# A change to a kernel

A Trainium2 kernel in Tile for eight cores. Each change is traced through the code before it is run; then its result is given, and at the end why.

## The inputs

From the reference program:

~~~python
D_MODEL = 1024
BATCH = 1
SEQ = 1024
DEPTH = 1
MEM_TOKENS = 256
N_MEM_HEADS = 4
DH_MEM = 128
MEM_WIDTH = N_MEM_HEADS * DH_MEM
N_DIFF_HEADS = 8
DH_DIFF = 64
DIFF_Q_WIDTH = N_DIFF_HEADS * 2 * DH_DIFF
DIFF_V_WIDTH = N_DIFF_HEADS * 2 * DH_DIFF
Q_BLOCK = 128
POOL_WINDOWS = (2, 4, 8, 16)
POOL_GROUPS = len(POOL_WINDOWS)
POOL_GROUP_WIDTH = 128
POOL_WIDTH = POOL_GROUPS * POOL_GROUP_WIDTH
N_BRANCHES = 3
IN_COLS = 2 * DIFF_Q_WIDTH + DIFF_V_WIDTH + POOL_WIDTH + MEM_WIDTH + N_BRANCHES * D_MODEL
D_FF = 2816
CONV_WIDTH = 3
NORM_EPS = 1e-6
kernel_name = "hybrid_diffattn_pool_memxattn_convffn"
_drawn_inputs = setup_float32
def setup_float32(seed: int = 0) -> dict:
    key = jax.random.key(0)
    ks = jax.random.split(key, 24)
    def nrm(k, shape, scale):
        return jax.random.normal(k, shape, jnp.float32) * scale
    def gain(k, n):
        return 1.0 + nrm(k, (DEPTH, n), 0.05)
    return {
        "x": nrm(ks[0], (BATCH, SEQ, D_MODEL), 1.0),
        "mem": nrm(ks[1], (BATCH, MEM_TOKENS, D_MODEL), 1.0),
        "norm_mix_pre": gain(ks[2], D_MODEL),
        "w_in": nrm(ks[3], (DEPTH, D_MODEL, IN_COLS), D_MODEL ** -0.5),
        "lambda_q1": nrm(ks[4], (DEPTH, DH_DIFF), 0.1),
        "lambda_k1": nrm(ks[5], (DEPTH, DH_DIFF), 0.1),
        "lambda_q2": nrm(ks[6], (DEPTH, DH_DIFF), 0.1),
        "lambda_k2": nrm(ks[7], (DEPTH, DH_DIFF), 0.1),
        "subln_g": gain(ks[8], 2 * DH_DIFF),
        "w_attn_branch": nrm(ks[9], (DEPTH, DIFF_V_WIDTH, D_MODEL), DIFF_V_WIDTH ** -0.5),
        "pool_w": nrm(ks[10], (DEPTH, POOL_GROUPS, POOL_GROUP_WIDTH, POOL_GROUP_WIDTH), POOL_GROUP_WIDTH ** -0.5),
        "pool_scale": gain(ks[11], POOL_WIDTH),
        "w_pool_branch": nrm(ks[12], (DEPTH, POOL_WIDTH, D_MODEL), POOL_WIDTH ** -0.5),
        "norm_mem": gain(ks[13], D_MODEL),
        "w_mem_kv": nrm(ks[14], (DEPTH, D_MODEL, 2 * MEM_WIDTH), D_MODEL ** -0.5),
        "w_mem_branch": nrm(ks[15], (DEPTH, MEM_WIDTH, D_MODEL), MEM_WIDTH ** -0.5),
        "w_out": nrm(ks[16], (DEPTH, D_MODEL, D_MODEL), D_MODEL ** -0.5),
        "norm_mix_post": gain(ks[17], D_MODEL),
        "norm_ffn_pre": gain(ks[18], D_MODEL),
        "w_up": nrm(ks[19], (DEPTH, D_MODEL, 2 * D_FF), D_MODEL ** -0.5),
        "conv_w": nrm(ks[20], (DEPTH, CONV_WIDTH, 2 * D_FF), CONV_WIDTH ** -0.5),
        "conv_b": nrm(ks[21], (DEPTH, 2 * D_FF), 0.02),
        "w_down": nrm(ks[22], (DEPTH, D_FF, D_MODEL), D_FF ** -0.5),
        "norm_ffn_post": gain(ks[23], D_MODEL),
    }
def setup_float32(seed=0):
    import zlib
    import numpy as np
    out = dict(_drawn_inputs(seed))
    spreads = {}
    factors = {'lambda_k1': 17.188,
     'lambda_q2': 20.771,
     'norm_mem': 8.0,
     'conv_b': 3.316,
     'subln_g': 8.0,
     'pool_scale': 8.0}
    for name, (base, spread) in spreads.items():
        noise = np.random.default_rng([zlib.crc32(name.encode()), seed]).standard_normal(out[name].shape)
        drawn = base * np.exp(spread * noise) if base else spread * noise
        out[name] = __import__('jax').numpy.asarray(drawn.astype(out[name].dtype))
    for name, factor in factors.items():
        out[name] = (out[name] * factor).astype(out[name].dtype)
    return out
def setup_inputs():
    return {k: jnp.asarray(v).astype(jnp.bfloat16) for k, v in setup_float32(0).items()}
~~~

## The kernel

This version passes the check below. Parts that the changes do not touch are left out, as marked.

~~~python
from concourse import bass, mybir
from concourse.masks import make_identity
BF = mybir.dt.bfloat16
F32 = mybir.dt.float32
ALU = mybir.AluOpType
ACTF = mybir.ActivationFunctionType
AX = mybir.AxisListType
S, D, EPS = 1024, 1024, 1e-6
KB = D // 128
PAD = 18
WIN = 146
HW = 130
SLOT = 196
DFF = 2816
NEG = -1.0e30
def input_shard_spec():
    return {}
def kernel(tc, ins, outs):
    nc = tc.nc
    pid = nc.partition_id()
    groups = [list(range(8))]
    DEP = mybir.DependencyInfo(mybir.DependencyClass.Sync, mybir.DependencyReason.DATA)
    ORD = mybir.DependencyInfo(mybir.DependencyClass.NoSync, mybir.DependencyReason.DATA)
    def after(b, a, info=DEP):
        tc.add_manual_dep(b.ins, a.ins.name, info, reason="kernel order")
# ... lines 26 to 34 left out
    V, A, G, T, SY = nc.vector, nc.scalar, nc.gpsimd, nc.tensor, nc.sync
    from contextlib import ExitStack
    with ExitStack() as st:
        cst = st.enter_context(tc.tile_pool(name="cst", bufs=1))
        wts = st.enter_context(tc.tile_pool(name="wts", bufs=9))
        sm = st.enter_context(tc.tile_pool(name="sm", bufs=4))
        psg = st.enter_context(tc.tile_pool(name="psg", bufs=2, space=bass.MemoryType.PSUM))
        psf = st.enter_context(tc.tile_pool(name="psf", bufs=1, space=bass.MemoryType.PSUM))
        psh = st.enter_context(tc.tile_pool(name="psh", bufs=1, space=bass.MemoryType.PSUM))
        p1 = ExitStack()
        ph1 = p1.enter_context(tc.tile_pool(name="ph1", bufs=1))
        pe = ExitStack()
        xst = pe.enter_context(tc.tile_pool(name="xst", bufs=1))
        wmk = ph1.tile([128, 2, KB, 128], BF, name="wmk")
        wmq = ph1.tile([128, KB, 128], BF, name="wmq")
        hGm = ph1.tile([128, 8, KB, 32], BF, name="hGm")
        memT = ph1.tile([128, KB, 256], BF, name="memT")
        qT = ph1.tile([128, S], BF, name="qT")
        kT = ph1.tile([128, S], BF, name="kT")
        v = ph1.tile([128, 8, 128], BF, name="v")
        bias = ph1.tile([128, 1024], F32, name="bias")
        ob = ph1.tile([128, 8, 128], BF, name="ob")
        kTm = ph1.tile([128, 256], BF, name="kTm")
        vm = ph1.tile([128, 2, 128], BF, name="vm")
        qTm = ph1.tile([128, 512], BF, name="qTm")
        Pm = ph1.tile([128, 4, 256], BF, name="Pm")
        PTm = ph1.tile([128, 2, 512], BF, name="PTm")
        wu_p = ph1.tile([128, KB, 512], BF, name="wu_p")
        hw = ph1.tile([128, KB, WIN], BF, name="hw")
        u = ph1.tile([128, 4, WIN], F32, name="u")
        cnt = ph1.tile([128, 32], F32, name="cnt")
        cnt0 = ph1.tile([128, 32], F32, name="cnt0")
        ic = ph1.tile([128, 4, HW], F32, name="ic")
        ic0 = ph1.tile([128, 4, 32], F32, name="ic0")
        pp = ph1.tile([128, 4, HW], BF, name="pp")
        wsum = [ph1.tile([128, 4, WIN], F32, name=f"ws{g}") for g in range(2)]
        ptm = ph1.tile([128, HW], F32, name="ptm")
        snd = ph1.tile([128, 8, SLOT], BF, name="snd")
        wg = ph1.tile([128, KB, 384], BF, name="wg")
        hG = [ph1.tile([128, 8, 4, 128], BF, name=f"hG{p}") for p in range(2)]
        snd2 = ph1.tile([128, 8, 3, HW], BF, name="snd2")
        mh = pid // 2
        half = pid % 2
        xo = cst.tile([128, D], BF, name="xo")
        SY.dma_start(out=xo[:], in_=x[bass.ds(pid * 128, 128), :])
        xm = cst.tile([64, D], BF, name="xm")
        gcA = cst.tile([16, 128], BF, name="gcA")
        V.memset(xm[:], 0.0)
        A.dma_start(out=gcA[0:8, :], in_=ins["norm_mix_pre"][0, :].rearrange("(b p) -> b p", p=128))
        A.dma_start(out=gcA[8:16, :], in_=ins["norm_mem"][0, :].rearrange("(b p) -> b p", p=128))
        SY.dma_start(out=xm[0:PAD, :], in_=x[bass.ds((pid * 128 + 1024 - PAD) % 1024, PAD), :])
        SY.dma_start(out=xm[32:64, :], in_=ins["mem"][0, bass.ds(pid * 32, 32), :])
        ident = cst.tile([128, 128], BF, name="ident")
        make_identity(nc, ident[:])
        mhalf = cst.tile([128, 1], F32, name="mhalf")
        G.memset(mhalf[:], -0.5)
        i8 = cst.tile([128, 8], F32, name="i8")
        G.iota(i8[:], pattern=[[1, 8]], base=0, channel_multiplier=0, allow_small_or_imprecise_dtypes=True)
        epst = cst.tile([128, 1], F32, name="epst")
        V.memset(epst[:], EPS)
        warm = sm.tile([128, 1], F32, name="warm")
        A.activation(warm[:], epst[:], ACTF.Exp)
        wqkv = xst.tile([128, 3, KB, 128], BF, name="wqkv")
        for j in range(3):
            SY.dma_start(out=wqkv[:, j], in_=w_in[:, :, bass.ds(pid * 128 + j * 1024, 128)])
        def rstd_col(ss, scale, name, eps=EPS):
            if eps is not None:
                a = sm.tile([128, 1], F32, name=name + "_a", tag="rs_a")
                G.tensor_scalar(a[:], ss, scale, eps, op0=ALU.mult, op1=ALU.add)
                ss = a[:]
            b = sm.tile([128, 1], F32, name=name + "_b", tag="rs_b")
            G.tensor_tensor(b[:], ss, mhalf[:], op=ALU.pow)
            return b
        hmask = cst.tile([128, 1], F32, name="hmask")
        V.tensor_scalar(hmask[:], i8[:, bass.ds(pid, 1)], 1.0, None, op0=ALU.min)
        gcp = cst.tile([128, 16], F32, name="gcp")
        tp = psh.tile([128, 1024], BF, name="tpva", tag="h")
        T.transpose(tp[:, 0:16], gcA[:], ident[0:16, 0:16])
        A.copy(gcp[:], tp[:, 0:16])
        jk = xn = xst.tile([128, D], BF, name="xn")
        ssa = sm.tile([128, 2], F32, name="ssa")
# ... lines 116 to 118 left out
        var = sm.tile([128, 1], F32, name="var")
        V.scalar_tensor_tensor(var[:], ssa[:, 0:1], 1.0 / D, ssa[:, 1:2], op0=ALU.mult, op1=ALU.add)
        rso = sm.tile([128, 1], F32, name="rso")
        G.tensor_tensor(rso[:], var[:], mhalf[:], op=ALU.pow)
        V.tensor_scalar(xn[:], xo[:], rso[:], None, op0=ALU.mult)
        tpx = psg.tile([128, KB, 128], BF, name="tpx", tag="g")
        for k in range(KB):
            T.transpose(tpx[:, k], xn[:, k * 128:(k + 1) * 128], ident[:])
        gx = gcp[:, 0:8].unsqueeze(2)
        gm = gcp[:, 8:16].unsqueeze(2)
        hs = [xst.tile([128, 4, 128], BF, name=f"hs{p}") for p in range(2)]
        hm_s = xst.tile([128, KB, 32], BF, name="hm_s")
        V.tensor_tensor(hs[0][:], tpx[:, 0:4], gx[:, 0:4].broadcast_to([128, 4, 128]), op=ALU.mult)
        for k in range(4, 8):
            last = A.activation(hs[1][:, k - 4], tpx[:, k], ACTF.Copy, scale=gcp[:, k:k + 1])
        ssm = sm.tile([64, 1], F32, name="ssm")
        jm = xmn = xst.tile([64, D], BF, name="xmn")
        z = V.tensor_tensor_reduce(jm[:], xm[:], xm[:], 1.0 / D, EPS, op0=ALU.mult, op1=ALU.add, accum_out=ssm[:])
        after(z, last)
        rsm = sm.tile([64, 1], F32, name="rsm")
        G.tensor_tensor(rsm[:], ssm[:], mhalf[0:64, :], op=ALU.pow)
        V.tensor_scalar(rsm[0:32, :], rsm[0:32, :], hmask[0:32, :], None, op0=ALU.mult)
        V.tensor_scalar(xmn[:], xm[:], rsm[:], None, op0=ALU.mult)
        tpm = psg.tile([128, KB, 64], BF, name="tpm", tag="g")
        for k in range(KB):
            T.transpose(tpm[:, k], xmn[:, k * 128:(k + 1) * 128], ident[0:64, 0:64])
        V.tensor_tensor(hm_s[:], tpm[:, :, 32:64], gm.broadcast_to([128, KB, 32]), op=ALU.mult)
        with tc.collective(replica_groups=groups, shared_outs=[hG[0][:], hG[1][:], hGm[:]], sems=3) as cc:
            for p, (dst, src) in enumerate(((hG[0], hs[0]), (hG[1], hs[1]), (hGm, hm_s))):
                cc.remote_dma_broadcast_einops(dst[:].rearrange("p r k t -> p r (k t)"), src[:].rearrange("p k t -> p (k t)"),
                                               remote_sem=cc.sems[p], repeat="R p f -> S p R f")
            for p, dst in enumerate((hG[0], hG[1], hGm)):
                cc.wait_inc(cc.sems[p], 16, acquire=[dst[:]])
            trig = cc.triggers[1]
        V.tensor_tensor(hw[:, :, 0:PAD], tpm[:, :, 0:PAD], gx.broadcast_to([128, KB, PAD]), op=ALU.mult)
        for p in range(2):
            V.tensor_copy(hw[:, 4 * p:4 * p + 4, PAD:WIN], hs[p][:])
        bulk = []
        def load(out, in_, first=None, cuts=1):
            n = out.shape[1]
            for c in range(cuts):
                a, b = n * c // cuts, n * (c + 1) // cuts
                d = SY.dma_start(out=out[:, a:b], in_=in_[:, a:b])
                if first is not None and c == 0:
                    after(d, first)
                if len(bulk) >= 4:
                    after(d, bulk[-4])
                bulk.append(d)
# ... lines 167 to 170 left out
        lamv = cst.tile([128, 4, 64], BF, name="lamv")
        for j, nm in enumerate(("lambda_q1", "lambda_k1", "lambda_q2", "lambda_k2")):
            after(SY.dma_start(out=lamv[:, j], in_=ins[nm][0:1, :].broadcast_to([128, 64])), trig)
        gcol = cst.tile([128, 128], BF, name="gcol")
        z = G.memset(gcol[:], 0.0)
        after(z, last)
        rows = {}
        r = 0
        for nm, src, n in (
            ("subln", ins["subln_g"][0, :], 1),
            ("mix_post", ins["norm_mix_post"][0, :], 8),
            ("ffn_pre", ins["norm_ffn_pre"][0, :], 8),
            ("pool_scale", ins["pool_scale"][0, :], 4),
            ("conv_b", ins["conv_b"][0, :], 44),
# ... lines 185 to 189 left out
        pw = cst.tile([128, 4, 128], BF, name="pw")
        load(pw[:], ins["pool_w"][0, :, :, :].rearrange("g c d -> c g d"))
        cwr = cst.tile([44, 3, 128], BF, name="cwr")
        after(SY.dma_start(out=cwr[:], in_=ins["conv_w"][0, :, :].rearrange("j (b p) -> b j p", p=128)), trig)
        rcv = cst.tile([128, 8, SLOT], BF, name="rcv")
        rcv2 = cst.tile([128, 24, HW], BF, name="rcv2")
        rcv2v = rcv2[:].rearrange("p (r j) f -> p r j f", r=8)
        slt = cst.tile([128, 8], F32, name="slt")
# ... lines 198 to 200 left out
        sl = cst.tile([128, 1], F32, name="sl")
# ... lines 202 to 210 left out
        ones = cst.tile([128, 128], BF, name="ones")
# ... lines 212 to 214 left out
        ps_s = pss.enter_context(tc.tile_pool(name="pss", bufs=2, space=bass.MemoryType.PSUM))
        pqk = [ps_s.tile([128, 1024], F32, name=f"pqk{j}", tag="S") for j in range(2)]
        for p in range(2):
            for j in range(2):
                for kk in range(4):
                    for hh in range(2):
                        T.matmul(pqk[j][:, hh * 512:(hh + 1) * 512].rearrange("p (r t) -> p r t", r=4),
                                 lhsT=wqkv[:, j, 4 * p + kk, :], rhs=hG[p][:, 4 * hh:4 * hh + 4, kk],
                                 start=(p == 0 and kk == 0), stop=(p == 1 and kk == 3))
        A.activation(qT[:], pqk[0][:], ACTF.Copy, scale=0.125)
        V.tensor_copy(kT[:], pqk[1][:])
        for grp in (1, 0):
            ps = psg.tile([128, 4, 128], F32, name=f"psv{grp}", tag="g")
            for i in range(4):
                for k in range(KB):
                    T.matmul(ps[:, i, :], lhsT=hG[k // 4][:, grp * 4 + i, k % 4], rhs=wqkv[:, 2, k, :],
                             start=(k == 0), stop=(k == KB - 1))
            if grp:
                A.copy(v[:, grp * 4:(grp + 1) * 4, :], ps[:])
            else:
                vev = V.tensor_copy(v[:, grp * 4:(grp + 1) * 4, :], ps[:])
        lj = xst.tile([128, 64], F32, name="lj")
        ls = cst.tile([128, 2], F32, name="ls")
# ... lines 238 to 240 left out
        le = cst.tile([128, 2], F32, name="le")
        A.activation(le[:], ls[:], ACTF.Exp)
        nlam = cst.tile([128, 1], F32, name="nlam")
        V.scalar_tensor_tensor(nlam[:], le[:, 1:2], -0.2, le[:, 0:1], op0=ALU.add, op1=ALU.subtract)
        gc = cst.tile([128, 128], F32, name="gc")
        tp = psh.tile([128, 1024], BF, name="tpv", tag="h")
        z = T.transpose(tp[:, 0:128], gcol[:], ident[:])
        after(z, vev)
        V.tensor_copy(gc[:], tp[:, 0:128])
        def col(nm, b):
            return gc[:, rows[nm] + b:rows[nm] + b + 1]
        def cols(nm, b0, b1, w):
            return gc[:, rows[nm] + b0:rows[nm] + b1].unsqueeze(2).broadcast_to([128, b1 - b0, w])
        sub8 = cst.tile([128, 1], F32, name="sub8")
# ... lines 255 to 257 left out
        att = pss.enter_context(tc.tile_pool(name="att", bufs=2, reuse_waits="tile"))
        oss = sm.tile([128, 8], F32, name="oss")
        Pt, Lt = {}, {}
        def scores(i):
            W = 128 * (i + 1)
            l = sm.tile([128, 2], F32, name=f"l{i}", tag="l")
            Ps, Ss = [], []
            for c in range(2):
                Ss.append(ps_s.tile([128, 1024], F32, name=f"S{i}{c}", tag="S"))
            for a in range(0, W, 512):
                b = min(W, a + 512)
                for c in range(2):
                    T.matmul(Ss[c][:, a:b], lhsT=qT[c * 64:(c + 1) * 64, i * 128:(i + 1) * 128],
                             rhs=kT[c * 64:(c + 1) * 64, a:b], start=True, stop=True)
            for c in range(2):
                t = att.tile([128, 1024], F32, name=f"t{i}{c}", tag="t")
                nm = sm.tile([128, 1], F32, name=f"nm{i}{c}", tag="nm")
                V.tensor_tensor_reduce(t[:, 0:W], Ss[c][:, 0:W], bias[:, 896 - 128 * i:1024], -1.0, 3.0e38,
                                       op0=ALU.add, op1=ALU.min, accum_out=nm[:])
                P = att.tile([128, 1024], BF, name=f"P{i}{c}", tag=f"P{c}")
                A.activation(P[:, 0:W], t[:, 0:W], ACTF.Exp, bias=nm[:], scale=-1.0, accum_out=l[:, c:c + 1])
                Ps.append(P)
            Pt[i], Lt[i] = Ps, l
        def values(i):
            Ps, l = Pt[i], Lt[i]
            rc = sm.tile([128, 2], F32, name=f"rc{i}", tag="rc")
            V.reciprocal(rc[:], l[:])
            dg = att.tile([128, 2, 128], BF, name=f"dg{i}", tag="dg")
            V.tensor_scalar(dg[:, 0], ident[:], rc[:, 0:1], None, op0=ALU.mult)
            V.tensor_scalar(dg[:, 1], ident[:], rc[:, 1:2], nlam[:], op0=ALU.mult, op1=ALU.mult)
            AT = att.tile([128, 8, 128], BF, name=f"AT{i}", tag="AT")
            for q0 in range(0, i + 1, 4):
                q1 = min(i + 1, q0 + 4)
                ps = psg.tile([128, 4, 128], F32, name=f"psat{i}{q0}", tag="g")
                for kb in range(q0, q1):
                    T.matmul(ps[:, kb - q0], lhsT=Ps[0][:, kb * 128:(kb + 1) * 128], rhs=dg[:, 0], start=True, stop=False)
                    T.matmul(ps[:, kb - q0], lhsT=Ps[1][:, kb * 128:(kb + 1) * 128], rhs=dg[:, 1], start=False, stop=True)
                if i % 2 == 0 or q0:
                    A.copy(AT[:, q0:q1], ps[:, 0:q1 - q0])
                else:
                    V.tensor_copy(AT[:, q0:q1], ps[:, 0:q1 - q0])
            o = psg.tile([128, 512], F32, name=f"o{i}", tag="g")
            for kb in range(i + 1):
                T.matmul(o[:, 0:128], lhsT=AT[:, kb], rhs=v[:, kb], start=(kb == 0), stop=(kb == i))
            A.copy(ob[:, i], o[:, 0:128])
            jk = sm.tile([128, 128], BF, name=f"ajk{i}", tag="ajk", bufs=2)
            V.tensor_tensor_reduce(jk[:], ob[:, i], ob[:, i], 1.0 / 128, EPS, op0=ALU.mult, op1=ALU.add, accum_out=oss[:, i:i + 1])
        def finish(a, b):
            n = b - a
            rs = sm.tile([128, 8], F32, name=f"ors{a}")
            G.tensor_tensor(rs[:, a:b], oss[:, a:b], mhalf[:].broadcast_to([128, n]), op=ALU.pow)
            V.tensor_tensor(ob[:, a:b], ob[:, a:b], rs[:, a:b].unsqueeze(2).broadcast_to([128, n, 128]), op=ALU.mult)
            tp = psh.tile([128, 8, 128], BF, name=f"tpa{a}", tag="h")
            for i in range(a, b):
                T.transpose(tp[:, i - a], ob[:, i], ident[:])
            A.activation(snd[:, a:b, 2:HW], tp[:, 0:n], ACTF.Copy, scale=sub8[:])
            c = min(b, 7)
            V.tensor_copy(snd[:, a + 1:c + 1, 0:2], snd[:, a:c, 128:130])
        def gate(j):
            for hh in range(2):
                ps = psf.tile([128, 4, 128], F32, name=f"psg{j}{hh}", tag="f")
                for k in range(KB):
                    T.matmul(ps[:], lhsT=wg[:, k, j * 128:(j + 1) * 128], rhs=hG[k // 4][:, 4 * hh:4 * hh + 4, k % 4],
                             start=(k == 0), stop=(k == KB - 1))
                tanh = A.activation(snd2[:, 4 * hh:4 * hh + 4, j, 2:HW], ps[:], ACTF.Tanh, scale=0.5)
            V.tensor_copy(snd2[:, 1:8, j, 0:2], snd2[:, 0:7, j, 128:130])
            return tanh
# ... lines 325 to 331 left out
        ps = psh.tile([128, 2, 256], F32, name="pskm", tag="h")
# ... lines 333 to 340 left out
        ps = psh.tile([128, 512], F32, name="psqm", tag="h")
        for k in range(KB):
            T.matmul(ps[:].rearrange("p (r j) -> p r j", r=8), lhsT=wmq[:, k, :], rhs=hG[k // 4][:, :, k % 4, bass.ds(half * 64, 64)], start=(k == 0), stop=(k == KB - 1))
        A.activation(qTm[:], ps[:], ACTF.Copy, scale=128.0 ** -0.5)
        scores(3)
        values(4)
        nmm = sm.tile([128, 4], F32, name="nmm")
        lm = sm.tile([128, 4], F32, name="lm")
        for tpr in range(2):
            ps = psh.tile([128, 2, 256], F32, name=f"pssm{tpr}", tag="h")
# ... lines 351 to 357 left out
        rlm = sm.tile([128, 4], F32, name="rlm")
# ... lines 359 to 366 left out
        tp = psh.tile([128, 2, 512], BF, name="tppm", tag="h")
# ... lines 368 to 371 left out
        ps = psh.tile([128, 512], F32, name="psom", tag="h")
# ... lines 373 to 381 left out
        with tc.collective(replica_groups=groups, shared_outs=[rcv[:]], sems=1) as cc:
            cc.remote_dma_broadcast_einops(rcv[:], snd[:], remote_sem=cc.sems[0], rearrange="R p S f -> S p R f")
            cc.wait_inc(cc.sems[0], 16, acquire=[rcv[:]])
        gate(0)
        gate(1)
        pid128 = sm.tile([128, 1], F32, name="pid128")
# ... lines 388 to 396 left out
        for gp in range(2):
            ps = psf.tile([128, 2, 256], F32, name=f"psu{gp}", tag="f")
# ... lines 399 to 413 left out
        yp = cst.tile([128, 4, HW], BF, name="yp")
        for g in range(4):
            ps = psh.tile([128, 512], F32, name=f"psyp{g}", tag="h")
# ... lines 417 to 419 left out
        with tc.collective(replica_groups=groups, shared_outs=[rcv2[:]], sems=1) as cc:
            cc.remote_dma_broadcast_einops(rcv2[:].rearrange("p (r j) f -> p r (j f)", r=8), snd2[:].rearrange("p s j f -> p s (j f)"),
                                           remote_sem=cc.sems[0], rearrange="R p S f -> S p R f")
            cc.wait_inc(cc.sems[0], 16, acquire=[rcv2[:]])
        pss.close()
        p1.close()
        psi = st.enter_context(tc.tile_pool(name="psi", bufs=4, space=bass.MemoryType.PSUM))
        pha = st.enter_context(tc.tile_pool(name="pha", bufs=1, reuse_waits="tile"))
        wtb = st.enter_context(tc.tile_pool(name="wtb", bufs=7, reuse_waits="tile"))
        ph2 = st.enter_context(tc.tile_pool(name="ph2", bufs=1, reuse_waits="tile"))
        def wtile(name, shape, early):
            return (wts if early else wtb).tile(shape, BF, name=name, tag="w")
# ... lines 432 to 439 left out
        gpost = ph2.tile([128, D], BF, name="gpost")
# ... lines 441 to 443 left out
        wup = []
# ... lines 445 to 449 left out
        SY.dma_start(out=gpost[:], in_=ins["norm_ffn_post"][0:1, :].broadcast_to([128, D]))
# ... lines 451 to 456 left out
        cw = cst.tile([128, 3, 44], F32, name="cw")
        tp2 = psg.tile([128, 3, 64], BF, name="tpc", tag="g")
# ... lines 459 to 461 left out
        xT = pha.tile([128, KB, HW], F32, name="xT", tag="xT")
        tp = psg.tile([128, KB, 128], BF, name="tpxo", tag="g")
# ... lines 464 to 466 left out
        tph = psg.tile([128, KB, 32], BF, name="tpxh", tag="g")
        for k in range(KB):
            T.transpose(tph[:, k], xm[0:32, k * 128:(k + 1) * 128], ident[0:32, 0:32])
        V.tensor_scalar(xT[:, :, 0:2], tph[:, :, 16:18], hmask[:], None, op0=ALU.mult)
        xTb = pha.tile([128, KB, HW], BF, name="xTb")
        G.tensor_copy(xTb[:], xT[:])
        sx = pha.tile([128, KB, HW], BF, name="sx")
        G.tensor_tensor(sx[:], xT[:], xT[:], op=ALU.mult)
        xg = pha.tile([128, KB, HW], BF, name="xg")
        G.tensor_tensor(xg[:], xT[:], cols("ffn_pre", 0, KB, HW), op=ALU.mult)
        gh = cst.tile([128, KB], F32, name="gh")
        G.tensor_scalar(gh[:], gc[:, rows["mix_post"]:rows["mix_post"] + 8], 0.5, None, op0=ALU.mult)
        gf = cst.tile([128, KB], F32, name="gf")
        G.tensor_tensor(gf[:], gh[:], gc[:, rows["ffn_pre"]:rows["ffn_pre"] + 8], op=ALU.mult)
        twos = cst.tile([128, 128], BF, name="twos")
        G.memset(twos[:], 2.0)
        om = pha.tile([128, 4, HW], BF, name="om")
# ... lines 484 to 487 left out
        mix = ph2.tile([128, KB, HW], BF, name="mix")
        tgv = rcv2[:].rearrange("p (b d) f -> p d b f", b=3)
        for d in range(KB):
            ps = psi.tile([128, 3, HW], F32, name=f"psb{d}", tag="i")
# ... lines 492 to 498 left out
            m3 = ph2.tile([128, 3, HW], BF, name=f"m3{d}", tag="m3", bufs=3)
            V.scalar_tensor_tensor(m3[:], tgv[:, d], 1.0, ps[:], op0=ALU.add, op1=ALU.mult)
            ma = ph2.tile([128, HW], BF, name=f"ma{d}", tag="ma", bufs=3)
            V.tensor_tensor(ma[:], m3[:, 0], m3[:, 1], op=ALU.add)
            V.tensor_tensor(mix[:, d], ma[:], m3[:, 2], op=ALU.add)
        yg = ph2.tile([128, KB, HW], BF, name="yg")
        sy = ph2.tile([128, KB, HW], BF, name="sy", tag="sy")
        sxy = ph2.tile([128, KB, HW], BF, name="sxy", tag="sxy")
        syy = ph2.tile([128, KB, HW], BF, name="syy", tag="sq")
        s_y = psg.tile([128, HW], F32, name="s_y", tag="g")
        s_x = psg.tile([128, HW], F32, name="s_x", tag="g")
        for k in range(KB):
            T.matmul(s_x[:], lhsT=ones[:], rhs=sx[:, k], start=(k == 0), stop=(k == KB - 1))
        mx = ph2.tile([128, HW], F32, name="mx")
# ... lines 513 to 515 left out
        s_xy = psh.tile([128, HW], F32, name="s_xy", tag="h")
        s_yy = psf.tile([128, HW], F32, name="s_yy", tag="f")
        yf = ph2.tile([128, KB, HW], BF, name="yf")
        for d0, d1 in ((0, 3), (3, 6), (6, 7), (7, 8)):
            ps = psi.tile([128, 3, HW], F32, name=f"pso{d0}", tag="i")
            for d in range(d0, d1):
                for k in range(KB):
                    T.matmul(ps[:, d - d0], lhsT=wo[d // 4][:, k, (d % 4) * 128:(d % 4 + 1) * 128], rhs=mix[:, k],
                             start=(k == 0), stop=(k == KB - 1))
            z = A.activation(sy[:, d0:d1], ps[:, 0:d1 - d0], ACTF.Square, scale=0.5)
            after(z, table, ORD)
            V.tensor_tensor(yg[:, d0:d1], ps[:, 0:d1 - d0], gh[:, d0:d1].unsqueeze(2).broadcast_to([128, d1 - d0, HW]), op=ALU.mult)
            V.tensor_tensor(sxy[:, d0:d1], yg[:, d0:d1], xTb[:, d0:d1], op=ALU.mult)
            V.tensor_tensor(syy[:, d0:d1], yg[:, d0:d1], yg[:, d0:d1], op=ALU.mult)
            for d in range(d0, d1):
                A.activation(yf[:, d], ps[:, d - d0], ACTF.Copy, scale=gf[:, d:d + 1])
            for dst, sq, w in ((s_y, sy, ones), (s_xy, sxy, twos), (s_yy, syy, ones)):
                for d in range(d0, d1):
                    T.matmul(dst[:], lhsT=w[:], rhs=sq[:, d], start=(d == 0), stop=(d == 7))
        def rsqrt_mean(s, nm):
            lv = ph2.tile([128, HW], F32, name=nm + "l")
            a = A.activation(lv[:], s, ACTF.Ln, scale=1.0 / D, bias=epst[:])
            after(a, table, ORD)
            r = ph2.tile([128, HW], F32, name=nm)
            A.activation(r[:], lv[:], ACTF.Exp, scale=-0.5)
            return r, lv
        r1, l1 = rsqrt_mean(s_y[:], "r1")
        r1h = ph2.tile([128, HW], BF, name="r1h")
        A.activation(r1h[:], l1[:], ACTF.Exp, scale=-0.5)
        q1 = ph2.tile([128, HW], F32, name="q1")
# ... lines 546 to 548 left out
        q4i = V.tensor_tensor(q1[:], q1[:], mx[:], op=ALU.add)
        l2 = q1
        A.activation(l2[:], q1[:], ACTF.Ln, scale=1.0 / D, bias=epst[:])
        r2 = ph2.tile([128, HW], BF, name="r2")
# ... lines 553 to 555 left out
        h2 = ph2.tile([128, KB, HW], BF, name="h2")
        def bc(r, n):
            return r[:].unsqueeze(1).broadcast_to([128, n, HW])
        for e in range(2):
            E = G if e else V
            z = E.tensor_tensor(yf[:, 4 * e:4 * e + 4], yf[:, 4 * e:4 * e + 4], bc(r1h, 4), op=ALU.mult)
            if e == 0:
                after(z, q4i, ORD)
            pool_last = E.tensor_tensor(yf[:, 4 * e:4 * e + 4], yf[:, 4 * e:4 * e + 4], xg[:, 4 * e:4 * e + 4], op=ALU.add)
        for e in range(2):
            h2i = V.tensor_tensor(h2[:, 4 * e:4 * e + 4], yf[:, 4 * e:4 * e + 4], bc(r2, 4), op=ALU.mult)
        x1 = ph2.tile([128, KB, HW], F32, name="x1", tag="x1")
        z = G.tensor_tensor(x1[:], yg[:], bc(r1, KB), op=ALU.mult)
        after(z, pool_last, ORD)
        G.tensor_tensor(x1[:], x1[:], xT[:], op=ALU.add)
        act = ph2.tile([128, 22, 128], BF, name="act")
        def up_mm(blk, ps, k0, k1, js=(0, 1)):
            for j in js:
                for k in range(k0, k1):
                    mm = T.matmul(ps[:, j], lhsT=wup[blk // 2][:, k, j, (blk % 2) * 128:(blk % 2 + 1) * 128], rhs=h2[:, k],
                                  start=(k == 0), stop=(k == KB - 1))
            return mm
        for c in range(11):
            for tt in range(2):
                blk = c * 2 + tt
                if blk == 0 or blk > 3:
                    ps = psi.tile([128, 2, HW], F32, name=f"psf{blk}", tag="i")
                if blk == 0:
                    first = [ps] + [psi.tile([128, 2, HW], F32, name=f"psf{b}", tag="i") for b in range(1, 4)]
                    for k0 in (0, 4):
                        for b in range(4):
                            up_mm(b, first[b], k0, k0 + 4, (0,))
                    for b in range(4):
                        up_mm(b, first[b], 0, KB, (1,))
                elif blk < 4:
                    ps = first[blk]
                else:
                    mm = up_mm(blk, ps, 0, KB)
                    if blk == 8:
                        up8 = mm
                res = []
                for j in range(2):
                    bi = j * 22 + blk
                    t0 = ph2.tile([128, 128], F32, name=f"c0{blk}{j}", tag=f"c0{j}", bufs=3)
                    z = A.activation(t0[:], ps[:, j, 0:128], ACTF.Identity, scale=cw[:, 0, bi:bi + 1], bias=col("conv_b", bi))
                    after(z, table2, ORD)
                    t1 = ph2.tile([128, 128], F32, name=f"c1{blk}{j}", tag=f"c1{j}", bufs=3)
                    V.scalar_tensor_tensor(t1[:], ps[:, j, 1:129], cw[:, 1, bi:bi + 1], t0[:], op0=ALU.mult, op1=ALU.add)
                    t2 = ph2.tile([128, 128], BF, name=f"c2{blk}{j}", tag=f"c2{j}", bufs=4)
                    V.scalar_tensor_tensor(t2[:], ps[:, j, 2:130], cw[:, 2, bi:bi + 1], t1[:], op0=ALU.mult, op1=ALU.add)
                    res.append(t2)
                ge = ph2.tile([128, 128], BF, name=f"ge{blk}", tag="ge", bufs=3)
                A.activation(ge[:], res[0][:], ACTF.Gelu_apprx_tanh)
                G.tensor_tensor(act[:, blk], ge[:], res[1][:], op=ALU.mult)
        x1b = ph2.tile([128, KB, HW], BF, name="x1b", tag="sy")
        G.tensor_copy(x1b[:, :, 0:128], x1[:, :, 2:HW])
        tp = psg.tile([128, KB, 128], BF, name="tpr", tag="g")
        for k in range(KB):
            after(T.transpose(tp[:, k], x1b[:, k, 0:128], ident[:]), up8, ORD)
        x1t = ph2.tile([128, D], BF, name="x1t")
        A.copy(x1t[:], tp[:].rearrange("p k t -> p (k t)"))
        mine = ph2.tile([128, KB * HW], BF, name="mine", tag="sxy")
        ff = pha.tile([128, KB * HW], F32, name="ff", tag="xT")
        ss2 = sm.tile([128, 2], F32, name="ss2")
        pd = [psg.tile([128, 512], F32, name=f"psd{j}", tag="g") for j in range(2)]
# ... lines 621 to 623 left out
        for j in range(2):
            jk = ph2.tile([128, 512], BF, name=f"fjk{j}", tag="fjk", bufs=1)
            A.activation(jk[:], pd[j][:], ACTF.Square, accum_out=ss2[:, j:j + 1])
            V.tensor_tensor(ff[:, j * 512:(j + 1) * 512], pd[j][:], gpost[:, j * 512:(j + 1) * 512], op=ALU.mult)
        sst = sm.tile([128, 1], F32, name="sst")
        G.tensor_tensor(sst[:], ss2[:, 0:1], ss2[:, 1:2], op=ALU.add)
        rf = rstd_col(sst[:], 1.0 / D, "f")
        for j in range(2):
            V.scalar_tensor_tensor(mine[:, j * 512:(j + 1) * 512], ff[:, j * 512:(j + 1) * 512], rf[:],
                                   x1t[:, j * 512:(j + 1) * 512], op0=ALU.mult, op1=ALU.add)
        every = [wtb.tile([128, 8, 512], BF, name=f"every{j}", tag="w") for j in range(2)]
        with tc.collective(replica_groups=groups, shared_outs=[e[:] for e in every], sems=2) as cc:
            for j in range(2):
                cc.remote_dma_broadcast_einops(every[j][:], mine[:, j * 512:(j + 1) * 512], remote_sem=cc.sems[j], repeat="R p f -> S p R f")
            for j in range(2):
                cc.wait_inc(cc.sems[j], 16, acquire=[every[j][:]])
        ov = outs[0][0, :, :].rearrange("(r p) f -> p r f", p=128)
        for j in range(2):
            SY.dma_start(out=ov[:, :, j * 512:(j + 1) * 512], in_=every[j][:])
~~~

## The check

Each version is built for the chip and then run in the instruction-level simulator with its race detector on. The run must end, and the outputs must be finite and agree with the reference within bounds. A version can fail by a data race, a semaphore race, a deadlock, NaN or inf, wrong values, a read of memory that it has not written, or a refusal by the build. The simulator fills memory that was never written with NaN and refuses most reads of bytes that still belong to an earlier tile. Tile gives a tile its slot at its first write; tiles of one tag take their slots in the order in which the code first writes them, while other ready work may be reordered; a deadlock over slots is found when the kernel is built. The race detector takes semaphore waits and drains, with what follows from them, as order. Queue order serves between TensorE's matmuls and transposes, except in the row-tile case below; on another engine it does not order a compute instruction's write after an earlier compute instruction's read, whatever the distance. It also counts as data races, when nothing orders them, two engines on one PSUM bank and 32-partition quadrant, reads included; two matmuls from different row tiles of one tiling mode into one bank and quadrant; and two Pool instructions in which different Q7 cores both read or both write the same 16 partitions, the cores being counted from each operand's start partition. A wait on an engine's compute instruction covers its earlier compute instructions. Most reads of SBUF or PSUM bytes last written under another tensor's name are refused, padding included.

## Change 1, to the kernel above

~~~diff
--- before.py
+++ after.py
@@ -1,4 +1,7 @@
 from concourse import bass, mybir
+from concourse.kernels.custom_comms.operand import DstId, remote_transfer
+from concourse.libnrt import (TRN2_NUM_CORES_PER_NODE, PhysicalAddress, get_dma_mask_from_physical,
+                              logical_to_physical_core_id)
 from concourse.masks import make_identity
 BF = mybir.dt.bfloat16
 F32 = mybir.dt.float32
@@ -71,7 +74,7 @@
         ptm = ph1.tile([128, HW], F32, name="ptm")
         snd = ph1.tile([128, 8, SLOT], BF, name="snd")
         wg = ph1.tile([128, KB, 384], BF, name="wg")
-        hG = [ph1.tile([128, 8, 4, 128], BF, name=f"hG{p}") for p in range(2)]
+        hG = [ph1.tile([128, 8, 2, 128], BF, name=f"hG{p}") for p in range(4)]
         snd2 = ph1.tile([128, 8, 3, HW], BF, name="snd2")
         mh = pid // 2
         half = pid % 2
@@ -120,17 +123,19 @@
         V.scalar_tensor_tensor(var[:], ssa[:, 0:1], 1.0 / D, ssa[:, 1:2], op0=ALU.mult, op1=ALU.add)
         rso = sm.tile([128, 1], F32, name="rso")
         G.tensor_tensor(rso[:], var[:], mhalf[:], op=ALU.pow)
-        V.tensor_scalar(xn[:], xo[:], rso[:], None, op0=ALU.mult)
-        tpx = psg.tile([128, KB, 128], BF, name="tpx", tag="g")
-        for k in range(KB):
-            T.transpose(tpx[:, k], xn[:, k * 128:(k + 1) * 128], ident[:])
+        dro = xst.tile([128, 128], BF, name="dro")
+        V.tensor_scalar(dro[:], ident[:], rso[:], None, op0=ALU.mult)
+        tpx = [psg.tile([128, 4, 128], F32, name=f"tpx{p}", tag="g") for p in range(2)]
+        for k in range(KB):
+            T.matmul(tpx[k // 4][:, k % 4], lhsT=xo[:, k * 128:(k + 1) * 128], rhs=dro[:], start=True, stop=True)
         gx = gcp[:, 0:8].unsqueeze(2)
         gm = gcp[:, 8:16].unsqueeze(2)
-        hs = [xst.tile([128, 4, 128], BF, name=f"hs{p}") for p in range(2)]
+        hs = [xst.tile([128, 2, 128], BF, name=f"hs{p}") for p in range(4)]
         hm_s = xst.tile([128, KB, 32], BF, name="hm_s")
-        V.tensor_tensor(hs[0][:], tpx[:, 0:4], gx[:, 0:4].broadcast_to([128, 4, 128]), op=ALU.mult)
-        for k in range(4, 8):
-            last = A.activation(hs[1][:, k - 4], tpx[:, k], ACTF.Copy, scale=gcp[:, k:k + 1])
+        for p in (0, 2):
+            V.tensor_tensor(hs[p][:], tpx[p // 2][:, 0:2], gx[:, 2 * p:2 * p + 2].broadcast_to([128, 2, 128]), op=ALU.mult)
+            for k in (2, 3):
+                last = A.activation(hs[p + 1][:, k - 2], tpx[p // 2][:, k], ACTF.Copy, scale=gcp[:, 2 * p + k:2 * p + k + 1])
         ssm = sm.tile([64, 1], F32, name="ssm")
         jm = xmn = xst.tile([64, D], BF, name="xmn")
         z = V.tensor_tensor_reduce(jm[:], xm[:], xm[:], 1.0 / D, EPS, op0=ALU.mult, op1=ALU.add, accum_out=ssm[:])
@@ -139,20 +144,21 @@
         G.tensor_tensor(rsm[:], ssm[:], mhalf[0:64, :], op=ALU.pow)
         V.tensor_scalar(rsm[0:32, :], rsm[0:32, :], hmask[0:32, :], None, op0=ALU.mult)
         V.tensor_scalar(xmn[:], xm[:], rsm[:], None, op0=ALU.mult)
-        tpm = psg.tile([128, KB, 64], BF, name="tpm", tag="g")
+        tpm = psh.tile([128, KB, 64], BF, name="tpm", tag="h")
         for k in range(KB):
             T.transpose(tpm[:, k], xmn[:, k * 128:(k + 1) * 128], ident[0:64, 0:64])
         V.tensor_tensor(hm_s[:], tpm[:, :, 32:64], gm.broadcast_to([128, KB, 32]), op=ALU.mult)
-        with tc.collective(replica_groups=groups, shared_outs=[hG[0][:], hG[1][:], hGm[:]], sems=3) as cc:
-            for p, (dst, src) in enumerate(((hG[0], hs[0]), (hG[1], hs[1]), (hGm, hm_s))):
+        with tc.collective(replica_groups=groups, shared_outs=[t[:] for t in hG] + [hGm[:]], sems=5) as cc:
+            pairs = list(zip(hG + [hGm], hs + [hm_s]))
+            for p, (dst, src) in enumerate(pairs):
                 cc.remote_dma_broadcast_einops(dst[:].rearrange("p r k t -> p r (k t)"), src[:].rearrange("p k t -> p (k t)"),
                                                remote_sem=cc.sems[p], repeat="R p f -> S p R f")
-            for p, dst in enumerate((hG[0], hG[1], hGm)):
+            for p, (dst, src) in enumerate(pairs):
                 cc.wait_inc(cc.sems[p], 16, acquire=[dst[:]])
-            trig = cc.triggers[1]
+            trig = cc.triggers[3]
         V.tensor_tensor(hw[:, :, 0:PAD], tpm[:, :, 0:PAD], gx.broadcast_to([128, KB, PAD]), op=ALU.mult)
-        for p in range(2):
-            V.tensor_copy(hw[:, 4 * p:4 * p + 4, PAD:WIN], hs[p][:])
+        for p in range(4):
+            V.tensor_copy(hw[:, 2 * p:2 * p + 2, PAD:WIN], hs[p][:])
         bulk = []
         def load(out, in_, first=None, cuts=1):
             n = out.shape[1]
@@ -214,20 +220,20 @@
         pss = ExitStack()
         ps_s = pss.enter_context(tc.tile_pool(name="pss", bufs=2, space=bass.MemoryType.PSUM))
         pqk = [ps_s.tile([128, 1024], F32, name=f"pqk{j}", tag="S") for j in range(2)]
-        for p in range(2):
+        for p in range(4):
             for j in range(2):
-                for kk in range(4):
+                for kk in range(2):
                     for hh in range(2):
                         T.matmul(pqk[j][:, hh * 512:(hh + 1) * 512].rearrange("p (r t) -> p r t", r=4),
-                                 lhsT=wqkv[:, j, 4 * p + kk, :], rhs=hG[p][:, 4 * hh:4 * hh + 4, kk],
-                                 start=(p == 0 and kk == 0), stop=(p == 1 and kk == 3))
+                                 lhsT=wqkv[:, j, 2 * p + kk, :], rhs=hG[p][:, 4 * hh:4 * hh + 4, kk],
+                                 start=(p == 0 and kk == 0), stop=(p == 3 and kk == 1))
         A.activation(qT[:], pqk[0][:], ACTF.Copy, scale=0.125)
         V.tensor_copy(kT[:], pqk[1][:])
         for grp in (1, 0):
             ps = psg.tile([128, 4, 128], F32, name=f"psv{grp}", tag="g")
             for i in range(4):
                 for k in range(KB):
-                    T.matmul(ps[:, i, :], lhsT=hG[k // 4][:, grp * 4 + i, k % 4], rhs=wqkv[:, 2, k, :],
+                    T.matmul(ps[:, i, :], lhsT=hG[k // 2][:, grp * 4 + i, k % 2], rhs=wqkv[:, 2, k, :],
                              start=(k == 0), stop=(k == KB - 1))
             if grp:
                 A.copy(v[:, grp * 4:(grp + 1) * 4, :], ps[:])
@@ -317,7 +323,7 @@
             for hh in range(2):
                 ps = psf.tile([128, 4, 128], F32, name=f"psg{j}{hh}", tag="f")
                 for k in range(KB):
-                    T.matmul(ps[:], lhsT=wg[:, k, j * 128:(j + 1) * 128], rhs=hG[k // 4][:, 4 * hh:4 * hh + 4, k % 4],
+                    T.matmul(ps[:], lhsT=wg[:, k, j * 128:(j + 1) * 128], rhs=hG[k // 2][:, 4 * hh:4 * hh + 4, k % 2],
                              start=(k == 0), stop=(k == KB - 1))
                 tanh = A.activation(snd2[:, 4 * hh:4 * hh + 4, j, 2:HW], ps[:], ACTF.Tanh, scale=0.5)
             V.tensor_copy(snd2[:, 1:8, j, 0:2], snd2[:, 0:7, j, 128:130])
@@ -340,7 +346,7 @@
         V.tensor_copy(vm[:], ps[:, 1].rearrange("p (m d) -> p m d", m=2))
         ps = psh.tile([128, 512], F32, name="psqm", tag="h")
         for k in range(KB):
-            T.matmul(ps[:].rearrange("p (r j) -> p r j", r=8), lhsT=wmq[:, k, :], rhs=hG[k // 4][:, :, k % 4, bass.ds(half * 64, 64)], start=(k == 0), stop=(k == KB - 1))
+            T.matmul(ps[:].rearrange("p (r j) -> p r j", r=8), lhsT=wmq[:, k, :], rhs=hG[k // 2][:, :, k % 2, bass.ds(half * 64, 64)], start=(k == 0), stop=(k == KB - 1))
         A.activation(qTm[:], ps[:], ACTF.Copy, scale=128.0 ** -0.5)
         scores(3)
         values(4)
@@ -469,15 +475,14 @@
             T.transpose(tph[:, k], xm[0:32, k * 128:(k + 1) * 128], ident[0:32, 0:32])
         V.tensor_scalar(xT[:, :, 0:2], tph[:, :, 16:18], hmask[:], None, op0=ALU.mult)
         xTb = pha.tile([128, KB, HW], BF, name="xTb")
-        G.tensor_copy(xTb[:], xT[:])
+        A.copy(xTb[:], xT[:])
         sx = pha.tile([128, KB, HW], BF, name="sx")
-        G.tensor_tensor(sx[:], xT[:], xT[:], op=ALU.mult)
+        A.activation(sx[:], xT[:], ACTF.Square)
         xg = pha.tile([128, KB, HW], BF, name="xg")
         G.tensor_tensor(xg[:], xT[:], cols("ffn_pre", 0, KB, HW), op=ALU.mult)
-        gh = cst.tile([128, KB], F32, name="gh")
-        G.tensor_scalar(gh[:], gc[:, rows["mix_post"]:rows["mix_post"] + 8], 0.5, None, op0=ALU.mult)
+        gp = gc[:, rows["mix_post"]:rows["mix_post"] + 8]
         gf = cst.tile([128, KB], F32, name="gf")
-        G.tensor_tensor(gf[:], gh[:], gc[:, rows["ffn_pre"]:rows["ffn_pre"] + 8], op=ALU.mult)
+        G.tensor_tensor(gf[:], gp, gc[:, rows["ffn_pre"]:rows["ffn_pre"] + 8], op=ALU.mult)
         twos = cst.tile([128, 128], BF, name="twos")
         G.memset(twos[:], 2.0)
         om = pha.tile([128, 4, HW], BF, name="om")
@@ -499,8 +504,9 @@
             m3 = ph2.tile([128, 3, HW], BF, name=f"m3{d}", tag="m3", bufs=3)
             V.scalar_tensor_tensor(m3[:], tgv[:, d], 1.0, ps[:], op0=ALU.add, op1=ALU.mult)
             ma = ph2.tile([128, HW], BF, name=f"ma{d}", tag="ma", bufs=3)
-            V.tensor_tensor(ma[:], m3[:, 0], m3[:, 1], op=ALU.add)
-            V.tensor_tensor(mix[:, d], ma[:], m3[:, 2], op=ALU.add)
+            E = V if d == 7 else G
+            E.tensor_tensor(ma[:], m3[:, 0], m3[:, 1], op=ALU.add)
+            E.tensor_tensor(mix[:, d], ma[:], m3[:, 2], op=ALU.add)
         yg = ph2.tile([128, KB, HW], BF, name="yg")
         sy = ph2.tile([128, KB, HW], BF, name="sy", tag="sy")
         sxy = ph2.tile([128, KB, HW], BF, name="sxy", tag="sxy")
@@ -515,20 +521,23 @@
         after(table, z, ORD)
         s_xy = psh.tile([128, HW], F32, name="s_xy", tag="h")
         s_yy = psf.tile([128, HW], F32, name="s_yy", tag="f")
-        yf = ph2.tile([128, KB, HW], BF, name="yf")
+        yf = [ph2.tile([128, 4, HW], BF, name=f"yf{e}") for e in range(2)]
         for d0, d1 in ((0, 3), (3, 6), (6, 7), (7, 8)):
             ps = psi.tile([128, 3, HW], F32, name=f"pso{d0}", tag="i")
             for d in range(d0, d1):
                 for k in range(KB):
                     T.matmul(ps[:, d - d0], lhsT=wo[d // 4][:, k, (d % 4) * 128:(d % 4 + 1) * 128], rhs=mix[:, k],
                              start=(k == 0), stop=(k == KB - 1))
-            z = A.activation(sy[:, d0:d1], ps[:, 0:d1 - d0], ACTF.Square, scale=0.5)
+            yb = ph2.tile([128, 3, HW], BF, name=f"yb{d0}", tag="yb", bufs=3)
+            n = d1 - d0
+            z = A.activation(yb[:, 0:n], ps[:, 0:n], ACTF.Copy, scale=0.5)
             after(z, table, ORD)
-            V.tensor_tensor(yg[:, d0:d1], ps[:, 0:d1 - d0], gh[:, d0:d1].unsqueeze(2).broadcast_to([128, d1 - d0, HW]), op=ALU.mult)
+            A.activation(sy[:, d0:d1], yb[:, 0:n], ACTF.Square)
+            V.tensor_tensor(yg[:, d0:d1], yb[:, 0:n], gp[:, d0:d1].unsqueeze(2).broadcast_to([128, n, HW]), op=ALU.mult)
             V.tensor_tensor(sxy[:, d0:d1], yg[:, d0:d1], xTb[:, d0:d1], op=ALU.mult)
             V.tensor_tensor(syy[:, d0:d1], yg[:, d0:d1], yg[:, d0:d1], op=ALU.mult)
             for d in range(d0, d1):
-                A.activation(yf[:, d], ps[:, d - d0], ACTF.Copy, scale=gf[:, d:d + 1])
+                A.activation(yf[d // 4][:, d % 4], yb[:, d - d0], ACTF.Copy, scale=gf[:, d:d + 1])
             for dst, sq, w in ((s_y, sy, ones), (s_xy, sxy, twos), (s_yy, syy, ones)):
                 for d in range(d0, d1):
                     T.matmul(dst[:], lhsT=w[:], rhs=sq[:, d], start=(d == 0), stop=(d == 7))
@@ -557,52 +566,45 @@
         def bc(r, n):
             return r[:].unsqueeze(1).broadcast_to([128, n, HW])
         for e in range(2):
-            E = G if e else V
-            z = E.tensor_tensor(yf[:, 4 * e:4 * e + 4], yf[:, 4 * e:4 * e + 4], bc(r1h, 4), op=ALU.mult)
-            if e == 0:
-                after(z, q4i, ORD)
-            pool_last = E.tensor_tensor(yf[:, 4 * e:4 * e + 4], yf[:, 4 * e:4 * e + 4], xg[:, 4 * e:4 * e + 4], op=ALU.add)
-        for e in range(2):
-            h2i = V.tensor_tensor(h2[:, 4 * e:4 * e + 4], yf[:, 4 * e:4 * e + 4], bc(r2, 4), op=ALU.mult)
+            z = V.tensor_tensor(yf[e][:], yf[e][:], bc(r1h, 4), op=ALU.mult)
+            after(z, q4i if e == 0 else h2i, ORD)
+            V.tensor_tensor(yf[e][:], yf[e][:], xg[:, 4 * e:4 * e + 4], op=ALU.add)
+            h2i = V.tensor_tensor(h2[:, 4 * e:4 * e + 4], yf[e][:], bc(r2, 4), op=ALU.mult)
         x1 = ph2.tile([128, KB, HW], F32, name="x1", tag="x1")
         z = G.tensor_tensor(x1[:], yg[:], bc(r1, KB), op=ALU.mult)
-        after(z, pool_last, ORD)
         G.tensor_tensor(x1[:], x1[:], xT[:], op=ALU.add)
         act = ph2.tile([128, 22, 128], BF, name="act")
-        def up_mm(blk, ps, k0, k1, js=(0, 1)):
-            for j in js:
-                for k in range(k0, k1):
-                    mm = T.matmul(ps[:, j], lhsT=wup[blk // 2][:, k, j, (blk % 2) * 128:(blk % 2 + 1) * 128], rhs=h2[:, k],
-                                  start=(k == 0), stop=(k == KB - 1))
+        def up_mm(blk, ps, j, k0, k1):
+            for k in range(k0, k1):
+                mm = T.matmul(ps, lhsT=wup[blk // 2][:, k, j, (blk % 2) * 128:(blk % 2 + 1) * 128], rhs=h2[:, k],
+                              start=(k == 0), stop=(k == KB - 1))
             return mm
+        early = [psi.tile([128, 2, HW], F32, name=f"psf_{b}", tag="i") for b in range(4)]
+        for k0 in (0, 4):
+            for b in range(4):
+                up_mm(b // 2, early[b][:, 0], b % 2, k0, k0 + 4)
         for c in range(11):
             for tt in range(2):
                 blk = c * 2 + tt
-                if blk == 0 or blk > 3:
+                if blk < 2:
+                    pj = [early[blk * 2 + j][:, 0] for j in range(2)]
+                else:
                     ps = psi.tile([128, 2, HW], F32, name=f"psf{blk}", tag="i")
-                if blk == 0:
-                    first = [ps] + [psi.tile([128, 2, HW], F32, name=f"psf{b}", tag="i") for b in range(1, 4)]
-                    for k0 in (0, 4):
-                        for b in range(4):
-                            up_mm(b, first[b], k0, k0 + 4, (0,))
-                    for b in range(4):
-                        up_mm(b, first[b], 0, KB, (1,))
-                elif blk < 4:
-                    ps = first[blk]
-                else:
-                    mm = up_mm(blk, ps, 0, KB)
+                    pj = [ps[:, j] for j in range(2)]
+                    for j in range(2):
+                        mm = up_mm(blk, pj[j], j, 0, KB)
                     if blk == 8:
                         up8 = mm
                 res = []
                 for j in range(2):
                     bi = j * 22 + blk
                     t0 = ph2.tile([128, 128], F32, name=f"c0{blk}{j}", tag=f"c0{j}", bufs=3)
-                    z = A.activation(t0[:], ps[:, j, 0:128], ACTF.Identity, scale=cw[:, 0, bi:bi + 1], bias=col("conv_b", bi))
+                    z = A.activation(t0[:], pj[j][:, 0:128], ACTF.Identity, scale=cw[:, 0, bi:bi + 1], bias=col("conv_b", bi))
                     after(z, table2, ORD)
                     t1 = ph2.tile([128, 128], F32, name=f"c1{blk}{j}", tag=f"c1{j}", bufs=3)
-                    V.scalar_tensor_tensor(t1[:], ps[:, j, 1:129], cw[:, 1, bi:bi + 1], t0[:], op0=ALU.mult, op1=ALU.add)
+                    V.scalar_tensor_tensor(t1[:], pj[j][:, 1:129], cw[:, 1, bi:bi + 1], t0[:], op0=ALU.mult, op1=ALU.add)
                     t2 = ph2.tile([128, 128], BF, name=f"c2{blk}{j}", tag=f"c2{j}", bufs=4)
-                    V.scalar_tensor_tensor(t2[:], ps[:, j, 2:130], cw[:, 2, bi:bi + 1], t1[:], op0=ALU.mult, op1=ALU.add)
+                    V.scalar_tensor_tensor(t2[:], pj[j][:, 2:130], cw[:, 2, bi:bi + 1], t1[:], op0=ALU.mult, op1=ALU.add)
                     res.append(t2)
                 ge = ph2.tile([128, 128], BF, name=f"ge{blk}", tag="ge", bufs=3)
                 A.activation(ge[:], res[0][:], ACTF.Gelu_apprx_tanh)
@@ -622,21 +624,30 @@
             for j in range(2):
                 T.matmul(pd[j][:], lhsT=act[:, k], rhs=wdn[k // 4][:, k % 4, j * 512:(j + 1) * 512], start=(k == 0), stop=(k == 21))
         for j in range(2):
+            V.tensor_tensor(ff[:, j * 512:(j + 1) * 512], pd[j][:], gpost[:, j * 512:(j + 1) * 512], op=ALU.mult)
             jk = ph2.tile([128, 512], BF, name=f"fjk{j}", tag="fjk", bufs=1)
-            A.activation(jk[:], pd[j][:], ACTF.Square, accum_out=ss2[:, j:j + 1])
-            V.tensor_tensor(ff[:, j * 512:(j + 1) * 512], pd[j][:], gpost[:, j * 512:(j + 1) * 512], op=ALU.mult)
+            A.activation(jk[:], pd[1 - j][:], ACTF.Square, scale=1.0 / 32, accum_out=ss2[:, j:j + 1])
         sst = sm.tile([128, 1], F32, name="sst")
-        G.tensor_tensor(sst[:], ss2[:, 0:1], ss2[:, 1:2], op=ALU.add)
-        rf = rstd_col(sst[:], 1.0 / D, "f")
+        V.scalar_tensor_tensor(sst[:], ss2[:, 0:1], EPS, ss2[:, 1:2], op0=ALU.add, op1=ALU.add)
+        rf = rstd_col(sst[:], None, "f", eps=None)
+        every = [wtb.tile([128, 8, 512], BF, name=f"every{j}", tag="w") for j in range(2)]
         for j in range(2):
             V.scalar_tensor_tensor(mine[:, j * 512:(j + 1) * 512], ff[:, j * 512:(j + 1) * 512], rf[:],
                                    x1t[:, j * 512:(j + 1) * 512], op0=ALU.mult, op1=ALU.add)
-        every = [wtb.tile([128, 8, 512], BF, name=f"every{j}", tag="w") for j in range(2)]
+        ov = outs[0][0, :, :].rearrange("(r p) f -> p r f", p=128)
         with tc.collective(replica_groups=groups, shared_outs=[e[:] for e in every], sems=2) as cc:
-            for j in range(2):
-                cc.remote_dma_broadcast_einops(every[j][:], mine[:, j * 512:(j + 1) * 512], remote_sem=cc.sems[j], repeat="R p f -> S p R f")
-            for j in range(2):
-                cc.wait_inc(cc.sems[j], 16, acquire=[every[j][:]])
-        ov = outs[0][0, :, :].rearrange("(r p) f -> p r f", p=128)
-        for j in range(2):
-            SY.dma_start(out=ov[:, :, j * 512:(j + 1) * 512], in_=every[j][:])
+            for arm in tc.SwitchCoreId([mybir.EngineType.Pool, mybir.EngineType.SP], n=2 * TRN2_NUM_CORES_PER_NODE):
+                me = arm.logical % 8
+                here = logical_to_physical_core_id(arm.logical, arm.node_id_4 & 1, trn_type="TRN2")
+                to = logical_to_physical_core_id(arm.logical - me, arm.node_id_4 & 1, trn_type="TRN2")
+                free = get_dma_mask_from_physical(here, to)
+                mask = sum(1 << e for e in [e for e in range(16) if free >> e & 1][:8])
+                pa = PhysicalAddress.from_phys(to)
+                for j in range(2):
+                    cc.remote_dma_fused([remote_transfer(
+                        dst_ids=[DstId(rid=pa.rid, pnc=pa.pnc)], dma_engine_mask=mask, remote_sem=cc.sems[j].sem,
+                        src=mine[:, j * 512:(j + 1) * 512], dst=every[j][:, me])])
+                if me == 0:
+                    for j in range(2):
+                        cc.wait_inc(cc.sems[j], 64, acquire=[every[j][:]])
+                        SY.dma_start(out=ov[:, :, j * 512:(j + 1) * 512], in_=every[j][:])
~~~

### Trace

1. Hunks in order.
 - Imports: `DstId`, `remote_transfer`, core-id helpers.
 - `hG`: two tiles [128,8,4,128] become four [128,8,2,128].
 - Input norm: a diagonal `dro` and matmuls into two F32 `tpx` tiles (tag "g"); four `hs` tiles.
 - `tpm` moves from tag "g" to tag "h".
 - First collective: five pairs, `sems=5`, `trig = cc.triggers[3]`; `hw` copied from four pieces.
 - `pqk`, `psv`, `gate`, `psqm`: new `hG` indexing.
 - `xTb`, `sx` go to ScalarE; `gh` gives way to `gp`; `gf` loses its 0.5.
 - `ma`, `mix` go to GpSimd except at d=7.
 - `yf` becomes two tiles; a new `yb` stages the PSUM data.
 - The h2 chain runs all on VectorE; `pool_last` goes.
 - Up projection: `early`, four "i" tiles.
 - Tail: crossed reads of `pd`, mean scaling inside the Square, a send to core 0 only, and the output DMA on that core.

2. Input norm. `tpx[k // 4][:, k % 4]` has lhsT = xo block [128 tokens, 128 features] and rhs = diag(rso). The result is lhsT.T @ diag: feature rows, token columns, scaled by rstd, as the transpose of xn was. Each tile is 4·128·4 = 2048 B, one bank, the size tag "g" already held. Every matmul is its own start/stop group, so a later start clears bits but no data and harms no earlier result. `dro` rounds rstd to bf16, a relative error near 0.2–0.4 % per token, the size of the other bf16 roundings.

3. `hs` indices. p=0: `hs[0]` takes `tpx[0][:,0:2]` with gx 0:2, and k=2,3 fill `hs[1][:,0..1]` with gcp 2,3. p=2: `hs[2]` takes `tpx[1][:,0:2]` with gx 4:6, and k=2,3 fill `hs[3]` with gcp 6,7. All 1024 features are covered once. Do VectorE and ScalarE meet on one bank? Both read one tile; the Tile tracker serializes same-bank accesses of two engines within a tensor. The Trainium skill's PSUM page makes exactly such reads a collision, so this ordering is needed, and it is supplied.

4. `tpm` on tag "h", one slot. Size is 8·64·2 = 1024 B, under the 2048 B of `tpva`. Its predecessor is `tpva`, released by `A.copy(gcp...)`, which needs nothing from `tpm`. Its readers are `hm_s` and `hw[:, :, 0:PAD]`. Can the next "h" tile `tpv` wait in a circle? Its writer follows `vev`, while the `hw` read depends on `tpm` and `gcp` alone. No cycle.

5. First collective. `zip(hG + [hGm], hs + [hm_s])` gives five pairs with semaphores 0–4. Each broadcast still has eight senders, and each wait stays at 16 on its own semaphore. Flattened shapes: dst (k t) = 256, src 256; last pair 8·32 = 256 on both. `triggers[3]` is the last `hG` piece, as `[1]` was.

6. Consumers of `hG`. `pqk`: p=0 kk=0 uses weight 0 with start; p=1 kk=1 uses weight 3; p=3 kk=1 uses weight 7 with stop. Each hh half is 512 F32, one bank, so interleaved groups sit in distinct banks. `hG[k // 2][..., k % 2]` in the others gives k=0 → tile 0/0, k=5 → 2/1, k=7 → 3/1. Correct. `hw` pieces 2p:2p+2 cover 0..7.

7. Mixing arithmetic. Formerly yg = ps·0.5·g and yf = ps·0.5·g·ffn. Now yb = 0.5·ps, yg = yb·`gp`, yf = yb·gf with gf = g·ffn. Equal. sy = yb² = (0.5 ps)². For groups (0,3),(3,6),(6,7),(7,8), `yf[d // 4][:, d % 4]` writes d=3 to tile 0/3, d=4 to 1/0, d=7 to 1/3. The earlier loop variable named `gp` is spent before the new `gp` is assigned. `yb` has 3 slots of 780 B for four tiles; the fourth waits for `yb0`, whose readers need nothing of the fourth.

8. GpSimd `ma`/`mix`: operands `m3`, `ma`, `mix` are all SBUF and start at partition 0, so each Q7 core reads and writes its own 16 partitions. `m3` is written from PSUM by VectorE, which is legal. Tile supplies the waits. ScalarE's copy and Square of `xT` are legal on SBUF.

9. h2 chain. On e=0, `q4i` is used; on e=1, `h2i` already holds the instruction of e=0. So VectorE order is mult, add, h2 for half 0, then half 1. Does dropping `pool_last` lose a data wait? It was an ORD edge only, and `x1` reads `yg`, `r1`, `xT`, none written by the removed GpSimd work. Nothing depended on it for data.

10. Up projection. `early[b]` for b=0..3 holds (blk, j) = (0,0),(0,1),(1,0),(1,1), each in its own psi bank. k0=0 has start at k=0; k0=4 ends with stop at k=7. Interleaving four groups is safe because the banks differ. The consumer takes `early[blk*2+j][:,0]`: blk 1 takes early 2 and 3. blk 2 allocates a fifth "i" tile, which waits for early[0], freed by blk 0's conv reads. These need completed matmuls and nothing of the fifth tile. blk 21 runs the ordinary path; `up8` is set at blk 8. PSUM banks: psg 2, psf 1, psh 1, psi 4 = 8.

11. Final norm. j=0: VectorE reads `pd[0]`, ScalarE `pd[1]`; j=1 swaps them. Different tiles are different banks; the swap is ordered by the tracker. Square with scale 1/32 sums x²/1024; `ss2` columns 0 and 1 are both written. sst = sum + EPS, and `rstd_col(..., eps=None)` skips its affine and takes pow −0.5. Same value as before.

12. Tail sends. Each core sends `mine[:, j*512...]` to `every[j][:, me]` of core `arm.logical - me`, the first of its eight. Eight senders fill rows 0..7, each [128,512], so core 0's tiles are wholly written. Does 64 match? In the passing code a broadcast yields 16 from eight senders, two per sender: 16 engines over eight destinations, one increment each. Eight engines to one destination make 8 per sender, 8·8 = 64. No subset of increments meets it, and sems 0 and 1 are separate. The mask takes the first eight of `free`; whether every pair offers eight is not printed, and the Trainium skill does not say.

13. Are `every` slots free at the receiver? They remain in `shared_outs`, so the collective's readiness covers reuse of tag "w". The output DMA follows `wait_inc(..., 64, acquire=[every[j][:]])` inside the same arm, so it reads landed bytes. Cores 1–7 neither wait nor read `every`, so no hang arises from semaphores that stay at zero there.

14. Cores 1–7 no longer write `outs[0]`. If the check takes each core's copy this would fail; the text only says outputs must agree. Core 0's copy is complete. This stays open.

15. Weighing. Indices, scales, banks and counts all close. The riskiest new access is core 0's output read of `every[j]`, closed by the wait for 64. Residual risks are the engine-mask width and the one-core output. The forecast is a pass.

Verdict before the run: it passes the check (chance of passing: 71 in 100).

### Result

The version passed the check.

## Why change 1 passed

A near version read memory that it had not written, or went out of bounds:

~~~text
concourse.bass_interp.WorkerFailure: Worker process crashed during simulation: 2 (exit code 1)
Worker 2 raised RuntimeError: Attempt to read data for sbuf tensor every0_2306 (id: 404) accessed memory that's potentially conflicting with
- wup3_1070 (line 437, id: 183)
~~~

From that version to this one:

~~~diff
--- before.py
+++ after.py
@@ -635,6 +635,7 @@
             V.scalar_tensor_tensor(mine[:, j * 512:(j + 1) * 512], ff[:, j * 512:(j + 1) * 512], rf[:],
                                    x1t[:, j * 512:(j + 1) * 512], op0=ALU.mult, op1=ALU.add)
+        ov = outs[0][0, :, :].rearrange("(r p) f -> p r f", p=128)
         with tc.collective(replica_groups=groups, shared_outs=[e[:] for e in every], sems=2) as cc:
-            for arm in tc.SwitchCoreId([mybir.EngineType.Pool], n=2 * TRN2_NUM_CORES_PER_NODE):
+            for arm in tc.SwitchCoreId([mybir.EngineType.Pool, mybir.EngineType.SP], n=2 * TRN2_NUM_CORES_PER_NODE):
                 me = arm.logical % 8
                 here = logical_to_physical_core_id(arm.logical, arm.node_id_4 & 1, trn_type="TRN2")
@@ -650,5 +651,3 @@
                     for j in range(2):
                         cc.wait_inc(cc.sems[j], 64, acquire=[every[j][:]])
-        ov = outs[0][0, :, :].rearrange("(r p) f -> p r f", p=128)
-        for j in range(2):
-            SY.dma_start(out=ov[:, :, j * 512:(j + 1) * 512], in_=every[j][:])
+                        SY.dma_start(out=ov[:, :, j * 512:(j + 1) * 512], in_=every[j][:])
~~~

The change could most easily break at the output store. Every core sends to the first core of its group of eight, `arm.logical - me`, so only that core's `every[j]` is filled. Elsewhere the slots of tag "w" still hold earlier tiles.

In this version `SY.dma_start(...)` stands under `if me == 0:`, after `cc.wait_inc(cc.sems[j], 64, acquire=[every[j][:]])`. `EngineType.SP` is in the switch list, so the arm can carry the SP store. `wait_inc` alone executes nothing; `acquire=` makes the store in that arm wait for 64, which is 8 senders times 8 engines. All eight rows `every[j][:, me]` have then landed.

The near version issued the store after the switch, on every core. A dependent after the join waits for the largest count announced in any arm, and the join pads the other arms up to it. So that store was released on cores that had received nothing. Worker 2 was refused a read of `every0`, whose bytes may still belong to `wup3`. The message names that pair, `every0` and `wup3`, as potentially conflicting over those bytes. The deciding rule, that bytes of an earlier tile may not be read, comes from the check and the message.

On a chip. No chip run of this version is shown, and a pass in the simulator leaves that open.

The trace in hindsight. The forecast was right. Step 13 decided it: "Cores 1–7 neither wait nor read `every`" is what the near version broke. One reason in step 13 is false: the semaphores do not "stay at zero" on cores 1–7, because the join pads their counts up to 64. Its conclusion that no hang arises is still right, and the padding is why: every announced count is waited for at the end of the kernel, and the padded count meets that wait. The other steps hold.

The pass settles, in the simulator, step 14's doubt that only the first core writes `outs[0]`, and step 12's about the engine mask: eight per sender reached 64. Step 2's rounding of `dro` stayed within the bounds. Steps 12 and 13 rested on unprinted behaviour: `free`, and the collective's readiness for slot reuse.

To carry over. When a broadcast is replaced by a send to one core, check that each read of the receive buffer runs only on that core. A read placed after the switch is released on the others by the padded count.
